# A change to a kernel

A Trainium2 kernel in raw Bass. Each change is traced through the code before it is run; then its result is given, and at the end why.

## The inputs

From the reference program:

~~~python
D_MODEL = 1024
BATCH = 1
SEQ = 256
DEPTH = 2
HEAD_DIM = 64
ROPE_THETA = 10000.0
RET_HEADS = 4
RET_DK = 64
RET_DV = 64
RET_CHUNK = 128
SWA_Q_HEADS = 6
SWA_KV_HEADS = 2
SWA_WINDOW = 128
SWA_BLOCK = 128
MLA_HEADS = 6
MLA_Q_RANK = 384
MLA_KV_RANK = 256
MLA_NOPE = 64
MLA_ROPE = 32
MLA_V = 64
MLA_BLOCK = 128
RET_W = RET_HEADS * RET_DV
SWA_W = SWA_Q_HEADS * HEAD_DIM
MLA_W = MLA_HEADS * MLA_V
D_MIX = RET_W + SWA_W + MLA_W
IN_SIZES = (
    RET_HEADS * RET_DK,
    RET_HEADS * RET_DK,
    RET_W,
    RET_W,
    SWA_Q_HEADS * HEAD_DIM,
    SWA_KV_HEADS * HEAD_DIM,
    SWA_KV_HEADS * HEAD_DIM,
    MLA_Q_RANK,
    MLA_KV_RANK,
    MLA_ROPE,
)
IN_COLS = sum(IN_SIZES)
N_EXPERTS = 16
N_GROUPS = 4
EXPERTS_PER_GROUP = N_EXPERTS // N_GROUPS
TOP_K = 2
D_EXPERT = 256
DEEPNORM_ALPHA = (2 * DEPTH) ** 0.25
DEEPNORM_BETA = (8 * DEPTH) ** -0.25
LN_EPS = 1e-5
RMS_EPS = 1e-6
NEG_INF = -1e30
DEPTH_2 = 1
N_ATTN_HEADS = 8
ATTN_WIDTH = N_ATTN_HEADS * HEAD_DIM
def setup_inputs(seed=0):
    out = dict(first_inputs(seed))
    for name, value in second_inputs(seed + 1).items():
        if name != "x":
            out[name + "_2"] = value
    return out
def setup_inputs(seed=0):
    import zlib
    import numpy as np
    out = dict(_drawn_inputs(seed))
    spreads = {}
    factors = {'ret_gn_w': 8.0,
     'swa_sinks': 8.0,
     'mla_q_norm_w': 5.343,
     'mla_kv_norm_w': 5.265,
     'norm1_g_2': 4.31,
     'conv_b_2': 6.33,
     'b_rg_2': 38.221,
     'b_ig_2': 32.626,
     'q_norm_g_2': 8.0,
     'k_norm_g_2': 8.0,
     'norm2_g_2': 9.439}
    for name, (base, spread) in spreads.items():
        noise = np.random.default_rng([zlib.crc32(name.encode()), seed]).standard_normal(out[name].shape)
        drawn = base * np.exp(spread * noise) if base else spread * noise
        out[name] = __import__('jax').numpy.asarray(drawn.astype(out[name].dtype))
    for name, factor in factors.items():
        out[name] = (out[name] * factor).astype(out[name].dtype)
    return out
~~~

## The kernel

This version passes the check below. Parts that the changes do not touch are left out, as marked.

~~~python
from contextlib import ExitStack
import numpy as np
import concourse.bass as bass
from concourse import mybir
P = 128
SEQ, D, NL = 256, 1024, 2
T = SEQ // P
KD = D // P
HD = 64
RET_H, SWA_H, SWA_KV, MLA_H = 4, 6, 2, 6
Q_RANK, KV_RANK, NOPE, ROPE_D, MLA_VD = 384, 256, 64, 32, 64
DQ = NOPE + ROPE_D
# ... lines 13 to 16 left out
ST_H, CONV, D_FF, LRU_W = 8, 4, 4096, 512
FF_CHUNK = 256
N_CHUNK = D_FF // FF_CHUNK
ST_GROUP = 4
C_MLA = (RET_H + SWA_H) * HD // P
ALPHA = float((2 * NL) ** 0.25)
# ... lines 23 to 57 left out
FINAL_JOBS = [
    ("n1T0", 0), ("n1T1", 1), ("n1T2", 2), ("n1T3", 3),
    ("q0", 6), ("q1", 7), ("k0", 5), ("k1", 4),
    ("ssq0", 0), ("ssq1", 1), ("ssq2", 2), ("ssq3", 3),
    ("xl0", 0), ("z0", 6), ("z1", 7), ("z2", 5), ("z3", 4), ("xl1", 1), ("gl0", 2),
    ("sfx0", 3), ("sfx1", 0), ("sfx2", 1), ("sfx3", 2),
    ("z4", 6), ("z5", 7), ("z6", 5), ("z7", 4), ("gl1", 0),
    ("rg0", 1), ("rg1", 2), ("ig0", 3), ("ig1", 0), ("v0", 6),
    ("sfx4", 7), ("sfx5", 5), ("sfx6", 4), ("sfx7", 7), ("v1", 1),
    ("att0", 2), ("att1", 3),
    ("out0", 0), ("out1", 1), ("out2", 6), ("out3", 4),
    ("n2T0", 2), ("n2T1", 3), ("n2T2", 7), ("n2T3", 5),
    ("m0", 0), ("m1", 1), ("m2", 2), ("m3", 3),
    ("ff0", 6), ("ff1", 7),
]
# ... lines 73 to 79 left out
REPEATED = {"gu0": N_UNIT // 2, "gu1": N_UNIT // 2, "hT": N_UNIT, "sa0": 3, "sa1": 3,
            "ff0": N_CHUNK // 2, "ff1": N_CHUNK // 2}
# ... lines 82 to 156 left out
    for name, bank in jobs:
# ... lines 158 to 160 left out
def tables():
    pos = np.arange(SEQ, dtype=np.float32)
    row = np.arange(P)
    def rope_table(dim, first_row):
        half = dim // 2
        inv = (10000.0 ** (-np.arange(0, dim, 2, dtype=np.float32) / np.float32(dim))).astype(np.float32)
        ang = (pos[None, :] * inv[(row - first_row) % half][:, None]).astype(np.float32)
        sign = np.where((row - first_row) % dim < half, -1.0, 1.0)[:, None]
# ... lines 169 to 208 left out
class Link:
    def __init__(self, eng, sem, start=0):
        self.eng, self.sem, self.start, self.n = eng, sem, start, 0
    def note(self, ins):
        ins.then_inc(self.sem, 1)
        self.n += 1
    def __call__(self, ins):
        self.note(ins)
        self.eng.wait_ge(self.sem, self.start + self.n)
def build(nc, a, out):
    ctx = ExitStack()
    with ctx:
        def sb(name, shape):
            return ctx.enter_context(nc.sbuf_tensor(name, shape, F32))
        def sem(name):
            return ctx.enter_context(nc.semaphore(name))
# ... lines 225 to 233 left out
        LNB = sb("LNB", [P, 2, D])
# ... lines 235 to 327 left out
        st_qT, st_kT, st_v = ar.take(4, SEQ), ar.take(4, SEQ), ar.take(T, 512)
# ... lines 329 to 331 left out
        xn = LNB[:, :, :]
# ... lines 333 to 338 left out
        stS = tb("decay").rearrange("p (h c) -> p h c", h=ST_GROUP)
# ... lines 340 to 379 left out
        def free(name, l, m=0):
            bank, n = count_of(name, l)
            return psum_read[bank], n + m + 1
        def full(name, l, m=0):
            bank, n = count_of(name, l)
            return psum_full[bank], n + m + 1
        def read(name, l, m=0):
            bank, n = count_of(name, l)
            return psum_read[bank], n + m + 2
        def bank(name):
            return psum[(in_layer if name in in_layer else in_final)[name][0]]
        def made(name):
            return psum_full[(in_layer if name in in_layer else in_final)[name][0]], 1
        def took(name):
            return psum_read[(in_layer if name in in_layer else in_final)[name][0]], 1
# ... lines 395 to 429 left out
        dve_moe, dve_fin, act_fin = sem("dve_moe"), sem("dve_fin"), sem("act_fin")
        proj_in = [sem(f"proj_in{s}") for s in range(2)]
        proj_high, proj_low = ([sem(f"proj_{n}{s}") for s in range(3)] for n in ("high", "low"))
        rms_rooted, rms_rows = sem("rms_rooted"), sem("rms_rows")
        qk_squared, qk_rstd_ok = sem("qk_squared"), sem("qk_rstd_ok")
        bd_zero, pad_zero, conv_done = sem("bd_zero"), sem("pad_zero"), sem("conv_done")
# ... lines 436 to 441 stand in the diff
        ff_used, relu_done, stored = sem("ff_used"), sem("relu_done"), sem("stored")
        def token(t):
            return slice(t * P, (t + 1) * P)
# ... lines 445 to 447 left out
        def unit(m):
            return m + 1
# ... lines 450 to 488 left out
        def _(sp):
            for t in range(T):
                sp.dma_start(X[:, t, :], a["x"][0, t * P:(t + 1) * P, :]).then_inc(x_in[t], 16)
            for l in range(NL):
                w = a["w_in"][bass.ds(l, 1)].rearrange("o (p k) n -> p (o k) n", k=KD)
                sp.wait_ge(raw_free, l + 1)
                for half, landed in enumerate((raw0_in, raw0b_in)):
                    part = slice(half * KD // 2, (half + 1) * KD // 2)
# ... lines 497 to 544 left out
            for p, col in enumerate(PROJ_PAIRS):
                if p < 2:
                    sp.wait_ge(*rested(BLOCK_AT["BD"[p], LAST_RANK, PER_GRP - 1], NL - 1))
                else:
                    u = 2 * p - 3
                    sp.wait_ge(proj_low[u % 3], u // 3 + 1)
                s = proj_slot(2 * p)
                sp.dma_start(w_gu[s], w2[:, :, col:col + 512]).then_inc(proj_in[s], 16)
            wo = a["w_out_2"][0].rearrange("(c p) n -> p c n", p=P)
            sp.wait_ge(*full("gl1", NL))
            sp.dma_start(w_out[:, 0:4, :], wo[:, 0:4, :]).then_inc(wout_in, 16)
            sp.dma_start(w_out[:, 4:6, :], wo[:, 4:6, :]).then_inc(wout2_in, 16)
            sp.wait_ge(*full("v1", NL))
            sp.dma_start(w_out[:, 6:KD, :], wo[:, 6:KD, :]).then_inc(wout2_in, 16)
            def load_up(c, s):
                sp.dma_start(w_gu[s][:, :, 0:FF_CHUNK], a["w_up_2"][0].rearrange("(p k) n -> p k n", k=KD)[
                    :, :, bass.ds(c * FF_CHUNK, FF_CHUNK)]).then_inc(up_in[s], 16)
            def load_ff_down(c, s):
                sp.dma_start(w_dn[s], a["w_down_2"][0].rearrange("(g c p) n -> g p c n", c=2, p=P)[
                    bass.ds(c, 1)].rearrange("g p c n -> p (g c) n")).then_inc(down_in[s], 16)
# ... lines 565 to 567 left out
            def next_ff_up(m, s):
                sp.wait_ge(low_made[s], unit(m - 1))
                load_up(2 * m + s, s)
            def next_ff_down(m, s):
                sp.wait_ge(low_made[2 + s], unit(m - 1))
# ... lines 573 to 575 left out
            with sp.Fori(1, N_CHUNK // 2 - 1) as m:
# ... lines 577 to 579 left out
            for s in range(2):
                next_ff_down(N_CHUNK // 2 - 1, s)
            o = out.rearrange("o (t p) d -> p (o t) d", p=P)
            for t in range(T):
                sp.wait_ge(*read(f"m{2 * t}", NL))
                sp.wait_ge(*read(f"m{2 * t + 1}", NL))
# ... lines 586 to 588 left out
        def _(pool):
# ... lines 590 to 592 left out
            for l in range(NL):
# ... lines 594 to 631 left out
            with nc.allow_non_contiguous_dma(reason="small vectors"):
                for n, name in enumerate(("w_rg_2", "w_ig_2")):
                    for half in range(2):
                        pool.dma_start(w_bd[half * HD:(half + 1) * HD, n, :, half * HD:(half + 1) * HD],
                                       a[name][0].rearrange("(c h) i o -> h i c o", h=2)[half]).then_inc(bd_in, 16)
# ... lines 637 to 651 left out
            def mask_soft(h):
                pool.wait_ge(soft, h + 1)
                v = stS[:, h % ST_GROUP, :].rearrange("p (b c) -> p b c", c=P)[:, 0:3:2, :]
# ... lines 655 to 659 left out
            for h in range(ST_GROUP):
                mask_soft(h)
            for h in range(ST_GROUP):
                mask_weights(h)
            for h in range(ST_GROUP, ST_H):
                mask_soft(h)
            for h in range(ST_GROUP, ST_H):
                mask_weights(h)
        @block.scalar
        def _(act):
# ... lines 670 to 683 left out
            def high_up(slot, raw):
                nc.scalar.copy(WH_up[slot], raw).then_inc(high_made[slot], 1)
            def high_down(slot, s, loaded, n):
                act.wait_ge(loaded[s], n * 16)
                nc.scalar.copy(WH_dn[slot], w_dn[s]).then_inc(high_made[slot], 1)
            def high_proj(u):
# ... lines 690 to 692 left out
                if u < 2:
                    act.wait_ge(*(rested, done_with)[u](BLOCK_AT["D", LAST_RANK, PER_GRP - 3], NL - 1))
                elif u == 2:
                    act.wait_ge(*full("y3", NL - 1))
                else:
                    act.wait_ge(*full(PROJ_JOBS[u - 3], NL))
                nc.scalar.copy(PH[u % 3][:, :, :], raw_proj(u)).then_inc(proj_high[u % 3], 1)
# ... lines 700 to 711 left out
            def first_part_high(l):
                act.wait_ge(raw0_in, (l + 1) * 16)
                nc.scalar.copy(QH[0][:, FIRST_PART, 0:256], w_gate[0][:, FIRST_PART, :]).then_inc(first_high, 1)
            def second_part_high(l):
                act.wait_ge(raw0b_in, (l + 1) * 16)
                nc.scalar.copy(QH[0][:, SECOND_PART, 0:256], w_gate[0][:, SECOND_PART, :]).then_inc(unit_high[0], 1)
            for l in range(NL):
                def high_unit(u):
# ... lines 720 to 727 left out
                    for rows, cols, raw in unit_parts(u):
                        ins = nc.scalar.copy(as_raw(QH[u % 3][:, rows, cols], raw), raw)
                    ins.then_inc(unit_high[u % 3], 1)
                def high_block(*key):
# ... lines 732 to 736 left out
                    nc.scalar.copy(BH[pair_of(b)][:, :], raw[b % N_RAW]).then_inc(blk_high[pair_of(b)], 1)
                def high_x(n):
                    act.wait_ge(*full(f"xT{n}", l))
                    nc.scalar.copy(XTH[:, 2 * n:2 * n + 2, :], bank(f"xT{n}")[:, :]).then_inc(xt_high, 1)
# ... lines 741 to 759 left out
                nc.scalar.copy(swa_v, bank("swa_v")[:, 0:T * P]).then_inc(*took("swa_v"))
                high_unit(6)
                act.wait_ge(*full("ret_q", l))
                nc.scalar.copy(ret_qT, bank("ret_q")[:, :]).then_inc(*took("ret_q"))
                high_unit(7)
                act.wait_ge(*full("ret_k", l))
                nc.scalar.copy(ret_kT, bank("ret_k")[:, :]).then_inc(*took("ret_k"))
# ... lines 767 to 769 left out
                if l == 0:
                    nc.scalar.copy(before_r[:, :], tb("before"))
                    nc.scalar.copy(ones_r[:, :], ones).then_inc(counts_in, 1)
# ... lines 773 to 783 left out
                nc.scalar.copy(swa_kT, bank("swa_q2k")[:, SEQ:2 * SEQ]).then_inc(*took("swa_q2k"))
                for t in range(T):
                    act.wait_ge(*full(f"ret_vg{t}", l))
                    nc.scalar.copy(ret_v[:, t, :], bank(f"ret_vg{t}")[:, 0:256])
                    nc.scalar.activation(ret_g[:, t, :], bank(f"ret_vg{t}")[:, 256:512], ACT.Silu).then_inc(*took(f"ret_vg{t}"))
                act.wait_ge(*full("mla_kr", l))
                nc.scalar.copy(mla_kT[turn, :, :], spread(bank("mla_kr")[turn, 0:SEQ], 1, [P - NOPE, MLA_H, SEQ])).then_inc(*took("mla_kr"))
                exp_and_ln()
                softmax_exp("swa", l, swa_p1, swa_p0, 1.0)
                for n in range(3):
                    act.wait_ge(*full(f"mla_k{n}", l))
                    nc.scalar.copy(mla_kT[0:NOPE, 2 * n:2 * n + 2, :], bank(f"mla_k{n}")[0:NOPE, :]).then_inc(*took(f"mla_k{n}"))
                for t in range(T):
                    act.wait_ge(*full(f"mla_v{t}", l))
                    nc.scalar.copy(mla_v[:, t, :], bank(f"mla_v{t}")[:, 0:MLA_H * MLA_VD]).then_inc(*took(f"mla_v{t}"))
                act.wait_ge(ret_roped, (l + 1) * 2)
                act.wait_ge(wout_in, (l + 1) * 4 * 16)
                def high_out(c):
                    part = slice(2 * c, 2 * c + 2)
                    nc.scalar.copy(OUT_H[:, part, :], out_raw.rearrange("p (c n) -> p c n", c=KD)[:, part, :]).then_inc(out_high, 1)
                for c in OUT_ORDER[:3]:
                    high_out(c)
                for h in range(0, 6, 2):
                    act.wait_ge(*full(f"swa_pT{h}", l))
                    nc.scalar.copy(swa_pT[:, h, :], bank(f"swa_pT{h}")[:, 0:3 * P]).then_inc(*took(f"swa_pT{h}"))
                act.wait_ge(*full("swa_o0", l))
                nc.scalar.copy(ATT_H[:, 2:4, :], bank("swa_o0")[:, :]).then_inc(att_high, 1)
                act.wait_ge(*full("swa_o1", l))
                nc.scalar.copy(ATT_H[:, 4, :], bank("swa_o1")[:, 0:SEQ]).then_inc(att_high, 1)
# ... lines 813 to 823 left out
                nc.scalar.copy(ATT_H[:, 0:2, :], bank("ret_oT")[:, :]).then_inc(att_high, 1)
                for h in range(0, 6, 2):
                    act.wait_ge(*full(f"mla_pT{h}", l))
                    nc.scalar.copy(mla_pT[:, h, :], bank(f"mla_pT{h}")[:, 0:3 * P]).then_inc(*took(f"mla_pT{h}"))
                act.wait_ge(*full("mla_o0", l))
                nc.scalar.copy(ATT_H[:, 5:7, :], bank("mla_o0")[:, :]).then_inc(att_high, 1)
                act.wait_ge(*full("mla_o1", l))
                nc.scalar.copy(ATT_H[:, 7, :], bank("mla_o1")[:, 0:SEQ]).then_inc(att_high, 1)
                deviations(l, 0)
                def high_rows(t):
                    act.wait_ge(x1_ready, l * T + t + 1)
                    nc.scalar.copy(X1H[:, t, :], X[:, t, :]).then_inc(rows_high, 1)
                def features_of(n):
                    act.wait_ge(*full(f"x1T{n}", l))
                    nc.scalar.copy(XT[:, 4 * (n % 2):4 * (n % 2) + 4, token(n // 2)], bank(f"x1T{n}")[:, :]).then_inc(*took(f"x1T{n}"))
# ... lines 839 to 845 left out
                def selection_T(n):
                    act.wait_ge(*full(f"selT{n}", l))
                    nc.scalar.copy(SELT[:, n * 512:(n + 1) * 512], bank(f"selT{n}")[:, :]).then_inc(*took(f"selT{n}"))
                for k in range(KD):
                    act.wait_ge(*full(f"ga{k}", l))
                    nc.scalar.copy(XSA[:, 0, k, :], bank(f"ga{k}")[:, 0:2 * P]).then_inc(gathered, 1)
                selection_T(0)
                for k in range(KD):
                    act.wait_ge(*full(f"gb{k}", l))
                    nc.scalar.copy(XSC[:, k, :], bank(f"gb{k}")[:, 2 * P:2 * P + SMALL_W]).then_inc(small_gathered, 1)
                    nc.scalar.copy(XSB[:, :, 0, k, :], bank(f"gb{k}")[:, 0:2 * P].rearrange("p (g q) -> p g q", g=2)).then_inc(gathered, 1)
# ... lines 857 to 864 left out
                def hidden_high(n):
                    act.wait_ge(*full("hT", l, n))
                    if STEPS[n][0] == SMALL:
                        nc.scalar.copy(small_hid[n % 2], bank("hT")[:, 0:P]).then_inc(*took("hT"))
                    else:
                        nc.scalar.copy(HTH[n % 2][:, :], bank("hT")[:, 0:2 * P]).then_inc(hid_high, 1)
                def slot_high(slot):
                    jobs, m = SLOT_JOBS[slot]
                    for half, job in enumerate(jobs):
                        act.wait_ge(*full(job, l, m))
                        dst = YC[:, 0, :] if slot == SMALL else Y[slot][:, 0, half * 512:(half + 1) * 512]
                        nc.scalar.copy(dst, bank(job)[:, :]).then_inc(y_high, 1)
# ... lines 877 to 887 left out
                if l == NL - 1:
# ... lines 889 to 892 left out
                if l + 1 < NL:
# ... lines 894 to 896 left out
            link = Link(act, act_fin)
            def rms_rows_of(n):
                for t in range(T):
                    r, half = rss[:, t:t + 1], rss_half[:, t:t + 1]
                    if n == 0:
                        act.wait_ge(x_ready, NL * T + t + 1)
                        link(nc.scalar.activation(square_out[n], X[:, t, :], ACT.Square, scale=D ** -0.5, accum_out=r))
                        link(nc.scalar.activation(r, r, ACT.Ln, bias=tb("rms_eps")))
                    else:
                        act.wait_ge(*read(f"out{2 * t}", NL))
                        link(nc.scalar.activation(square_out[n][:, 0:512], X[:, t, 0:512], ACT.Square, scale=D ** -0.5, accum_out=half))
                        link(nc.scalar.activation(half, half, ACT.Identity, bias=tb("rms_eps")))
                        act.wait_ge(*read(f"out{2 * t + 1}", NL))
                        link(nc.scalar.activation(square_out[n][:, 0:512], X[:, t, 512:D], ACT.Square, scale=D ** -0.5, accum_out=r))
                        link(nc.scalar.activation(r, r, ACT.Ln, bias=half))
# ... lines 912 to 914 left out
            def high_features(prefix, gain):
                for n in range(4):
                    act.wait_ge(*full(f"{prefix}{n}", NL))
# ... lines 918 to 925 left out
            for n, name in enumerate(("q0", "q1", "k0", "k1")):
                act.wait_ge(*full(name, NL))
# ... lines 928 to 930 left out
            for n in range(4):
                act.wait_ge(*full(f"ssq{n}", NL))
                nc.scalar.activation(qk_rstd[:, n, :], bank(f"ssq{n}")[:, :], ACT.Ln, bias=tb("rms_eps"), scale=1.0 / HD
                                     ).then_inc(*took(f"ssq{n}"))
            for n in range(4):
                act.wait_ge(*read(f"ssq{n}", NL))
                nc.scalar.activation(qk_rstd[:, n, :], qk_rstd[:, n, :], ACT.Exp, scale=-0.5).then_inc(qk_rstd_ok, 1)
            high_proj(6)
            def recurrent_input(n):
                job = f"xl{n}"
                act.wait_ge(*full(job, NL))
# ... lines 942 to 944 left out
                nc.scalar.copy(xl_pad[:, 2 * n:2 * n + 2, CONV - 1:], bank(job)[:, :].rearrange("p (a b) -> p a b", b=SEQ)
                               ).then_inc(*took(job))
            def gate_input(n):
                act.wait_ge(*full(f"gl{n}", NL))
                nc.scalar.copy(glT[:, 2 * n:2 * n + 2, :], bank(f"gl{n}")[:, :]).then_inc(*took(f"gl{n}"))
            def copy_values(t):
                act.wait_ge(*full(f"v{t}", NL))
                nc.scalar.copy(st_v[:, t, :], bank(f"v{t}")[:, :]).then_inc(*took(f"v{t}"))
            def softplus_rests(heads):
                for h in heads:
                    act.wait_ge(*full(f"z{h}", NL))
# ... lines 956 to 962 left out
            def weight_part(h):
                act.wait_ge(*read(f"sfx{h}", NL))
# ... lines 965 to 968 left out
            softplus_rests(range(ST_GROUP))
            recurrent_input(1)
            high_proj(8)
            act.wait_ge(*read("k1", NL))
            gate_input(0)
            high_proj(9)
            for h in range(ST_GROUP):
                weight_part(h)
            softplus_rests(range(ST_GROUP, ST_H))
            gate_input(1)
            for n, (dst, b) in enumerate(((rgT, brg), (igT, big))):
                for c in range(4):
                    name = ("rg0", "rg1", "ig0", "ig1")[2 * n + c // 2]
                    if c % 2 == 0:
                        act.wait_ge(*full(name, NL))
# ... lines 984 to 989 left out
            nc.scalar.activation(lruT, rgT, ACT.Tanh, scale=-1.0).then_inc(lru_at, 1)
            act.wait_ge(gel_in, 1)
            nc.scalar.activation(gel, gel, ACT.Tanh, scale=float(np.sqrt(2.0 / np.pi))).then_inc(gel_t, 1)
# ... lines 993 to 1001 stand in the diff
            exp_and_ln()
            def high_chunk(s, n):
                act.wait_ge(up_in[s], n * 16)
# ... lines 1005 to 1010 left out
            high_features("n2T", n2g)
            def chunk_step(m, s, first=False, more_up=True, more_down=True):
                c = 2 * m + s
                if not first:
                    act.wait_ge(hid_ready, hidden(c - 2))
                act.wait_ge(*full(f"ff{s}", NL, m))
                nc.scalar.activation(sig[s], bank(f"ff{s}")[:, :], ACT.Relu).then_inc(relu_done, 1)
                if more_up:
                    high_chunk(s, m + 2)
                if more_down:
                    if not first:
                        act.wait_ge(ff_used, c)
                    high_down(3 - s, 1 - s, down_in, m + s + 1)
            chunk_step(0, 0, first=True)
            with act.Fori(1, N_CHUNK // 2 - 1) as m:
                chunk_step(m - 1, 1)
                chunk_step(m, 0)
            chunk_step(N_CHUNK // 2 - 2, 1)
            chunk_step(N_CHUNK // 2 - 1, 0, more_up=False)
            chunk_step(N_CHUNK // 2 - 1, 1, more_up=False, more_down=False)
        @block.tensor
        def _(pe):
            def product(dst, pairs, first=True, last=True):
                for n, (lhsT, rhs) in enumerate(pairs):
                    ins = nc.tensor.matmul(dst, lhsT, rhs, start=first and n == 0, stop=last and n == len(pairs) - 1)
                return ins
# ... lines 1037 to 1046 left out
            def split_product(dst, slot, cols):
                parts = split_features(slot, cols)
                for k in range(KD):
                    ins = product(dst, parts[3 * k:3 * k + 3], k == 0, k == KD - 1)
# ... lines 1051 to 1064 left out
            def split_down(slot, n, s, names, l, first, last):
# ... lines 1066 to 1071 left out
                ins = product(bank(names[n])[:, :], parts, first, last)
# ... lines 1073 to 1079 left out
            def transpose_rows(prefix, src, l, ready, n_ready, spare, n_warm):
                for t in range(T):
                    keep_warm(spare, l, n_warm[t])
                    pe.wait_ge(ready, n_ready + (t + 1))
                    for n in range(4):
                        name = f"{prefix}{n}"
                        if t == 0:
                            pe.wait_ge(*free(name, l))
                        for k in (2 * n, 2 * n + 1):
                            c = (k % 2) * SEQ + t * P
                            ins = nc.tensor.transpose(bank(name)[:, c:c + P], src[:, t, k:D:KD], ident)
                        if t == T - 1:
                            ins.then_inc(*made(name))
            def tile_of(name, n, w=SEQ):
                return bank(name)[:, n * w:(n + 1) * w]
# ... lines 1095 to 1101 left out
            def weighted_values(dst, v0, v1, pT):
                nc.tensor.matmul(dst, v0, pT[:, 0:2 * P], start=True, stop=False)
                return nc.tensor.matmul(dst[:, P:2 * P], v1, pT[:, 2 * P:3 * P], start=False, stop=True)
# ... lines 1105 to 1107 left out
            def scores(name, kq, l):
                for n in range(3):
                    job = f"{name}_s1_{n}"
                    pe.wait_ge(*free(job, l))
                    for h in (2 * n, 2 * n + 1):
# ... lines 1113 to 1116 left out
                        ins = nc.tensor.matmul(tile_of(job, h % 2), qT[:, P:2 * P], kT, start=True, stop=True)
                    ins.then_inc(*made(job))
                for n, heads in enumerate((range(4), range(4, 6))):
                    job = f"{name}_s0_{n}"
                    pe.wait_ge(*free(job, l))
                    for h in heads:
# ... lines 1123 to 1126 left out
                        ins = nc.tensor.matmul(tile_of(job, h % 4, P), qT[:, 0:P], kT[:, 0:P], start=True, stop=True)
                    ins.then_inc(*made(job))
            pe.wait_ge(ident_in, 16)
            for l in range(NL):
                transpose_rows("xT", X, l, x_ready, l * T, "lat0", (17, 5) if l else (0, 0))
                def split_tile(dst, u, c0):
                    for k in range(KD):
                        high, low = (w[u % 3][:, k, c0:c0 + P] for w in (QH, QL))
                        ins = product(dst, [(high, XTH[:, k, :]), (high, XTL[:, k, :]), (low, XTH[:, k, :])], k == 0, k == KD - 1)
                    return ins
                def split_rows(dst, u, t, w):
                    high, low = (q[u % 3][:, :, 0:w] for q in (QH, QL))
                    return product(dst, [pair for k in range(KD) for pair in (
# ... lines 1140 to 1154 left out
                def project(u):
# ... lines 1156 to 1159 left out
                    if u:
                        split_tile(tile_of(job, 0), u, 0)
                    else:
                        first_product(tile_of(job, 0), QH[0][:, :, 0:P], QL[0][:, :, 0:P], rows_high, first_unit_low,
                                      lambda n: pe.wait_ge(*read(f"xT{n}", l)))
                    split_tile(tile_of(job, 1), u, HD if job == "lat2" else P).then_inc(*made(job))
# ... lines 1166 to 1171 left out
                for t in range(T):
                    ins = split_rows(tile_of("swa_v", t, P), 3, t, P)
# ... lines 1174 to 1179 left out
                product(tile_of("lat_ssq", 0), [(ones, lat_sq[:, c, :]) for c in range(3)])
                product(tile_of("lat_ssq", 1), [(ones, lat_sq[:, c, :]) for c in (3, 4)]).then_inc(*made("lat_ssq"))
                project(6)
                project(7)
                for t in range(T):
                    pe.wait_ge(*free(f"ret_vg{t}", l))
                    for u in (8, 9):
                        unit_ready(u)
                        ins = split_rows(tile_of(f"ret_vg{t}", u - 8), u, t, 256)
# ... lines 1189 to 1204 left out
                for n in range(3):
                    pe.wait_ge(*free(f"mla_q{n}", l))
                    pe.wait_ge(*read("lat2", l))
                    for h in (2 * n, 2 * n + 1):
                        ins = product(tile_of(f"mla_q{n}", h % 2), [(w_uq[:, c, h, :], lat_n[:, c, :]) for c in range(3)])
# ... lines 1210 to 1285 left out
                def features_of(t):
                    pe.wait_ge(x1_ready, l * T + t + 1)
                    for n in (2 * t, 2 * t + 1):
                        job = f"x1T{n}"
                        pe.wait_ge(*free(job, l))
                        for k in range(4):
                            ins = nc.tensor.transpose(tile_of(job, k, P), X[:, t, 4 * (n % 2) + k:D:KD], ident)
                        ins.then_inc(*made(job))
                def router_part(t, half):
                    pe.wait_ge(*read(f"x1T{2 * t + half}", l))
                    return product(tile_of("router", t, N_EXP), [(XT[:, k, token(t)], router[:, k, :])
                                                                 for k in range(4 * half, 4 * half + 4)], half == 0, half == 1)
# ... lines 1298 to 1303 left out
                for half in range(2):
                    ins = router_part(1, half)
# ... lines 1306 to 1319 left out
                def gather(dst, k, cols):
                    return product(dst, [pair for t in range(T) for pair in (
                        (X1H[:, t, k * P:(k + 1) * P], SEL[:, t, cols]), (X1L[:, t, k * P:(k + 1) * P], SEL[:, t, cols]))])
                def selection_T(n, block, i):
                    return nc.tensor.transpose(tile_of(f"selT{n}", block, P), SEL[:, i % 2, (i // 2) * P:(i // 2 + 1) * P].bitcast(F32), ident)
                def slot_gates(g):
                    at = 2 * P + g * PER_GRP
                    return product(bank("selT2")[:, at:at + PER_GRP], [
# ... lines 1328 to 1349 left out
                def unit_up(n):
# ... lines 1351 to 1356 left out
                    for part, kind in enumerate("AB"):
# ... lines 1358 to 1364 left out
                        for k in range(KD // 2):
# ... lines 1366 to 1373 left out
                            else:
                                xh, xl = (XSA[:, x, kk, slot * P:(slot + 1) * P] if slot < 2 else XSB[:, slot - 2, x, kk, :]
                                          for x in range(2))
                                ins = product(bank(job)[:, :], [(xh, high[:, k, :]), (xh, low[:, k, :]), (xl, high[:, k, :])], first, end)
# ... lines 1378 to 1380 left out
                def hidden_T(n):
                    pe.wait_ge(*free("hT", l, n))
                    pe.wait_ge(*read(f"gu{n % 2}", l, n // 2))
                    for c in range(1 if STEPS[n][0] == SMALL else 2):
                        ins = nc.tensor.transpose(tile_of("hT", c, P), hsig[n % 2][:, c * P:(c + 1) * P], ident)
                    ins.then_inc(*made("hT"))
                def unit_down(n):
# ... lines 1388 to 1395 left out
                    if slot == SMALL:
                        rows = raw[b % N_RAW].rearrange("p (c h n) -> p c h n", c=2, h=2)
                        for c in range(2):
                            for half in range(2):
                                ins = nc.tensor.matmul(bank("sc")[half * HD:(half + 1) * HD, :], small_hid[n % 2][:, c * HD:(c + 1) * HD],
                                                       rows[:, c, half], start=first and c == 0, stop=end and c == 1)
                        if end:
                            ins.then_inc(*made("sc"))
                    else:
                        high, low = (w[pair_of(b)][:, :].rearrange("p (c n) -> p c n", c=2) for w in (BH, BL))
                        for half, job in enumerate(jobs):
                            cols, parts = slice(half * 512, (half + 1) * 512), []
# ... lines 1408 to 1410 left out
                            ins = product(bank(job)[:, :], parts, first, end)
# ... lines 1412 to 1415 left out
                def scatter(n, slots, first=False, last=False):
                    t, half = n // 2, n % 2
                    pairs = []
                    for g in slots:
                        to = SELT[:, g * SEQ + t * P:g * SEQ + (t + 1) * P]
                        if g == SMALL:
                            part = slice(half * HD, (half + 1) * HD)
                            pairs += [(to[part, :], YC[part, x, :]) for x in range(2)]
                        else:
                            pairs += [(to, Y[g][:, x, half * 512:(half + 1) * 512]) for x in range(2)]
                    ins = product(bank(f"y{n}")[:, :], pairs, first, last)
# ... lines 1427 to 1454 left out
            l = NL
            transpose_rows("n1T", xn, l, rms_rows, 0, "q0", (30, 2))
# ... lines 1457 to 1459 left out
            def rows_high(which, n):
                pe.wait_ge(xt_high, (NL + which) * 4 + n + 1)
            def project(u):
# ... lines 1463 to 1468 left out
                for c in range(2):
                    if u == 0 and c == 0:
                        first_product(tile_of(job, 0), PH[0][:, :, 0:P], PL[0][:, :, 0:P], lambda n: rows_high(0, n),
                                      lambda k: unit_ready(0) if k == 0 else None, lambda n: pe.wait_ge(*read(f"n1T{n}", l)))
                        continue
                    for k in range(KD):
                        high, low = (w[u % 3][:, k, c * P:(c + 1) * P] for w in (PH, PL))
                        ins = product(tile_of(job, c), [(high, XTH[:, k, :]), (high, XTL[:, k, :]), (low, XTH[:, k, :])],
                                      k == 0, k == KD - 1)
                ins.then_inc(*made(job))
            def gates():
                pe.wait_ge(bd_in, 64)
                pe.wait_ge(conv_done, 2)
                for n, pre in enumerate(("rg", "ig")):
                    for c in range(4):
# ... lines 1484 to 1486 left out
                        ins = nc.tensor.matmul(tile_of(job, c % 2), w_bd[:, n, c, :], conv_u[:, c, :], start=True, stop=True)
                        if c % 2 == 1:
                            ins.then_inc(*made(job))
            def head_sums(n):
                pe.wait_ge(*free(f"ssq{n}", l))
                pe.wait_ge(qk_squared, n + 1)
                nc.tensor.matmul(bank(f"ssq{n}")[:, :], tb("half_ones"), qk_sq[:, n, :], start=True, stop=True
                                 ).then_inc(*made(f"ssq{n}"))
            def values(t):
                pe.wait_ge(*free(f"v{t}", l))
                for u in (8, 9):
                    unit_ready(u)
# ... lines 1499 to 1504 stand in the diff
                pe.wait_ge(*free(job, l))
                key_major_scores(bank(job), st_kT[part, h // 2, :], st_qT[part, h // 2, :]).then_inc(*made(job))
            def suffix_of(h):
                job = f"sfx{h}"
                pe.wait_ge(*free(job, l))
                pe.wait_ge(masked_sp, h + 1)
                later, s = tb("later"), stS[:, h % ST_GROUP, :]
# ... lines 1512 to 1515 left out
            def out_part(n, chunks, first, last):
                ins = product(bank(f"out{n}")[:, :], [
                    ((XT if k < 4 else lruH)[:, k % 4, token(n // 2)], w_out[:, k, (n % 2) * 512:(n % 2 + 1) * 512])
                    for k in chunks], first, last)
                if last:
                    ins.then_inc(*made(f"out{n}"))
# ... lines 1522 to 1528 left out
            for h in range(ST_GROUP):
# ... lines 1530 to 1532 left out
            for h in range(ST_GROUP):
                suffix_of(h)
            for h in range(ST_GROUP, ST_H):
                z_of(h)
            project(7)
            gates()
            values(0)
# ... lines 1540 to 1548 stand in the diff
                pe.wait_ge(w_masked, h + 1)
                dst = tile_of(job, (h // 2) % 2)[(h % 2) * HD:(h % 2 + 1) * HD, :]
# ... lines 1551 to 1567 stand in the diff
                pe.wait_ge(*free(f"ff{s}", l, m))
                for c in range(2):
                    ins = split_product(tile_of(f"ff{s}", c), s, slice(c * P, (c + 1) * P))
                ins.then_inc(*made(f"ff{s}"))
            def first_chunk_up():
                pe.wait_ge(high_made[0], unit(0))
                pe.wait_ge(*free("ff0", l))
                first_product(tile_of("ff0", 0), WH_up[0][:, :, 0:P], WL_up[0][:, :, 0:P], lambda n: rows_high(1, n),
                              lambda k: pe.wait_ge(low_made[0], unit(0)) if k == 0 else None, lambda n: pe.wait_ge(*read(f"n2T{n}", l)))
                split_product(tile_of("ff0", 1), 0, slice(P, 2 * P)).then_inc(*made("ff0"))
            def chunk_down(m, s, first=False, last=False):
                pe.wait_ge(low_made[2 + s], unit(m))
# ... lines 1580 to 1587 left out
            with pe.Fori(1, N_CHUNK // 2) as m:
# ... lines 1589 to 1592 left out
            chunk_down(N_CHUNK // 2 - 1, 1, last=True)
        @block.vector
        def _(dve):
            v = nc.vector
            def layer_norm(l, link, which, jobs, loaded, done):
                base = l * 4 + (which - 1) * T
                def summed(t):
                    for half in range(2):
                        job = jobs[2 * t + half]
                        part = X[:, t, half * 512:(half + 1) * 512]
                        dve.wait_ge(*full(job, l))
                        ins = v.scalar_tensor_tensor(part, part, ALPHA, bank(job)[:, :], ALU.mult, ALU.add,
                                                     accum_out=row_sum[:, t, half:half + 1]).then_inc(*took(job))
                    for half in range(2):
                        dve.wait_ge(*read(jobs[2 * t + half], l))
# ... lines 1608 to 1637 left out
            def softmax_maxima(name, l, link, p1, p0, scale, between=None):
# ... lines 1639 to 1641 left out
                if between:
                    between()
# ... lines 1644 to 1672 left out
            def low_down(slot, s, n):
                dve.wait_ge(high_made[slot], n)
                v.tensor_tensor(WL_dn[slot], w_dn[s], WH_dn[slot].bitcast(F32), ALU.subtract).then_inc(low_made[slot], 1)
# ... lines 1676 to 1682 left out
            v.memset(marks[:, 9 + 2 * T + 1 + NL:10 + 2 * T + 1 + NL], 0.0).then_inc(raw_free, 1)
# ... lines 1684 to 1686 left out
            for l in range(NL):
                link = Link(dve, dve_link, l * DVE_LINKS)
# ... lines 1689 to 1772 left out
                for half in range(2):
                    at = N_GRP * P + half * SMALL_W
# ... lines 1775 to 1861 left out
                def slot_low(slot):
# ... lines 1863 to 1865 left out
                    for half, job in enumerate(jobs):
                        dve.wait_ge(y_high, l * (2 * N_SLOT - 1) + n + half + 1)
                        y = YC[:, :, :] if slot == SMALL else Y[slot][:, :, half * 512:(half + 1) * 512]
# ... lines 1869 to 1883 left out
                if l == NL - 1:
# ... lines 1885 to 1890 left out
            l = NL
            link = Link(dve, dve_fin)
            dve.wait_ge(final_in, 14 * 16)
            v.memset(xl_pad[:, :, 0:CONV - 1], 0.0).then_inc(pad_zero, 1)
            v.tensor_scalar(qg2, qg2, HD ** -0.5, None, ALU.mult)
# ... lines 1896 to 1905 stand in the diff
                    for k in (2 * n, 2 * n + 1):
                        ins = v.scalar_tensor_tensor(XTL[:, k, :], bank(f"{prefix}{n}")[:, (k % 2) * SEQ:(k % 2 + 1) * SEQ],
                                                     gain[:, k:k + 1], XTH[:, k, :].bitcast(F32), ALU.mult, ALU.subtract)
                    ins.then_inc(*took(f"{prefix}{n}"))
            scale_rows(0)
# ... lines 1911 to 1940 left out
            def soft_parts(h):
                z = bank(f"z{h}")[:, 0:3 * P]
                dve.wait_ge(log1pd, h + 1)
                v.scalar_tensor_tensor(stS[:, h % ST_GROUP, :], z, 0.0, stW[:, h, :], ALU.max, ALU.add).then_inc(soft, 1)
# ... lines 1945 to 1953 left out
            for h in range(ST_GROUP):
                soft_parts(h)
            low_proj(8)
            for h in range(ST_GROUP):
# ... lines 1958 to 1960 left out
            for h in range(ST_GROUP, ST_H):
# ... lines 1962 to 1975 left out
            for h in range(ST_GROUP, ST_H):
# ... lines 1977 to 1989 left out
            def add_rows(prefix, tiles=range(4)):
                for n in tiles:
                    job, part = f"{prefix}{n}", X[:, n // 2, (n % 2) * 512:(n % 2 + 1) * 512]
                    dve.wait_ge(*full(job, l))
                    v.tensor_tensor(part, part, bank(job)[:, :], ALU.add).then_inc(*took(job))
# ... lines 1995 to 2012 stand in the diff
            mlp = Link(dve, dve_moe, 2 * (N_CHUNK // 2 - 1))
            for s in range(2):
                chunk_step(mlp, N_CHUNK // 2 - 1, s, more_up=False)
            add_rows("m")
# ... lines 2017 to 2032 left out
~~~

## The check

Each version is built for the chip and then run in the instruction-level simulator with its race detector on. The run must end, and the outputs must be finite and agree with the reference within bounds. A version can fail by a data race, a semaphore race, a deadlock, NaN or inf, wrong values, a read of memory that it has not written, or a refusal by the build. The simulator fills memory that was never written with NaN and refuses most reads of bytes that still belong to an earlier tile. The race detector takes semaphore waits and drains, with what follows from them, as order. Queue order serves between TensorE's matmuls and transposes, except in the row-tile case below; on another engine it does not order a compute instruction's write after an earlier compute instruction's read, whatever the distance. It also counts as data races, when nothing orders them, two engines on one PSUM bank and 32-partition quadrant, reads included; two matmuls from different row tiles of one tiling mode into one bank and quadrant; and two Pool instructions in which different Q7 cores both read or both write the same 16 partitions, the cores being counted from each operand's start partition. A wait on an engine's compute instruction covers its earlier compute instructions. Most reads of SBUF or PSUM bytes last written under another tensor's name are refused, padding included.

## Change 1, to the kernel above

~~~diff
--- before.py
+++ after.py
@@ -436,6 +436,7 @@
         consts2 = sem("consts2")
         log1pd, soft, masked_sp = sem("log1pd"), sem("soft"), sem("masked_sp")
         wexp, w_masked = sem("wexp"), sem("w_masked")
+        first_values, first_values_read = sem("first_values"), sem("first_values_read")
         lru_la, lru_at, lru_m2, lru_sq, gel_in, gel_t, lru_mix, sp_lam = (
             sem(n) for n in ("lru_la", "lru_at", "lru_m2", "lru_sq", "gel_in", "gel_t", "lru_mix", "sp_lam"))
         up_in, down_in = [sem(f"up_in{s}") for s in range(2)], [sem(f"down_in{s}") for s in range(2)]
@@ -993,9 +994,12 @@
             copy_values(0)
             for h in range(ST_GROUP, ST_H):
                 weight_part(h)
+            act.wait_ge(first_values, 1)
+            nc.scalar.copy(st_v[:, 1, 0:256], bank("v1")[:, 0:256]).then_inc(first_values_read, 1)
             act.wait_ge(lru_m2, 1)
             nc.scalar.activation(lruT, lruT, ACT.Sqrt).then_inc(lru_sq, 1)
-            copy_values(1)
+            act.wait_ge(*full("v1", NL))
+            nc.scalar.copy(st_v[:, 1, 256:512], bank("v1")[:, 256:512]).then_inc(*took("v1"))
             for n in range(2):
                 act.wait_ge(*full(f"att{n}", NL))
                 nc.scalar.copy(XT[:, 2 * n:2 * n + 2, :], bank(f"att{n}")[:, :]).then_inc(*took(f"att{n}"))
@@ -1499,6 +1503,8 @@
                     ins = product(tile_of(f"v{t}", u - 8), [pair for k in range(KD) for pair in (
                         (XTH[:, k, token(t)], PH[u % 3][:, k, :]), (XTH[:, k, token(t)], PL[u % 3][:, k, :]),
                         (XTL[:, k, token(t)], PH[u % 3][:, k, :]))])
+                    if t == 1 and u == 8:
+                        ins.then_inc(first_values, 1)
                 ins.then_inc(*made(f"v{t}"))
             def z_of(h):
                 job, part = f"z{h}", slice((h % 2) * HD, (h % 2 + 1) * HD)
@@ -1540,9 +1546,11 @@
             for h in range(ST_GROUP, ST_H):
                 suffix_of(h)
             values(1)
-            for t in range(T):
-                pe.wait_ge(*read(f"v{t}", l))
+            pe.wait_ge(*read("v0", l))
+            pe.wait_ge(first_values_read, 1)
             for h in range(ST_H):
+                if h == ST_GROUP:
+                    pe.wait_ge(*read("v1", l))
                 job = f"att{h // 4}"
                 if h % 4 == 0:
                     pe.wait_ge(*free(job, l))
@@ -1551,17 +1559,20 @@
                 ins = weighted_values(dst, st_v[:, 0, h * HD:(h + 1) * HD], st_v[:, 1, h * HD:(h + 1) * HD], stW[:, h, :])
                 if h % 4 == 3:
                     ins.then_inc(*made(job))
-            pe.wait_ge(*read("att0", l))
-            pe.wait_ge(*read("att1", l))
             pe.wait_ge(wout_in, (4 * NL + 1) * 16)
             for n in range(4):
                 pe.wait_ge(*free(f"out{n}", l))
-                out_part(n, range(4), True, False)
+                if n == 0:
+                    pe.wait_ge(*read("att0", l))
+                out_part(n, range(2), True, False)
+                if n == 0:
+                    pe.wait_ge(*read("att1", l))
+                out_part(n, range(2, 4), False, False)
             pe.wait_ge(wout2_in, 2 * 16)
             pe.wait_ge(lru_mix, 1)
             for n in range(4):
                 out_part(n, range(4, KD), False, True)
-            transpose_rows("n2T", xn, l, rms_rows, T, "ff0", (6, 4))
+            transpose_rows("n2T", xn, l, rms_rows, T, "ff0", (0, 8))
             keep_warm("ff0", l, 2)
             def chunk_up(m, s):
                 pe.wait_ge(low_made[s], unit(m))
@@ -1896,10 +1907,12 @@
             v.tensor_scalar(brg, brg, 0.5, None, ALU.mult)
             v.tensor_scalar(big, big, 0.5, None, ALU.mult)
             v.scalar_tensor_tensor(sp_e, lam, -1.0, lam, ALU.mult, ALU.min).then_inc(consts2, 1)
-            def scale_rows(n):
+            def scale_rows(n, between=None):
                 for t in range(T):
                     dve.wait_ge(rms_rooted, n * T + t + 1)
                     v.tensor_scalar(xn[:, t, :], X[:, t, :], rss[:, t:t + 1], None, ALU.mult).then_inc(rms_rows, 1)
+                    if between and t == 0:
+                        between()
             def low_features(prefix, gain, which):
                 for n in range(4):
                     dve.wait_ge(xt_high, (NL + which) * 4 + n + 1)
@@ -1995,18 +2008,23 @@
             dve.wait_ge(*full("att1", l))
             for s in range(2):
                 low_up(s, w_gate[s], unit(0))
-            add_rows("out")
-            scale_rows(1)
+            low_down(2, 0, unit(0))
+            add_rows("out", range(3))
+            scale_rows(1, lambda: add_rows("out", range(3, 4)))
             low_features("n2T", n2g, 1)
-            def chunk_step(mlp, m, s, more_up=True):
+            def chunk_step(mlp, m, s, more_up=True, more_down=True):
                 dve.wait_ge(relu_done, 2 * m + s + 1)
                 v.tensor_tensor(sig[s], sig[s], bank(f"ff{s}")[:, :], ALU.mult).then_inc(*took(f"ff{s}"))
                 dve.wait_ge(*read(f"ff{s}", l, m))
                 split_hidden(mlp, s)
                 if more_up:
                     low_up(s, w_gate[s], unit(m + 1))
-                low_down(2 + s, s, unit(m))
-            with dve.Fori(0, N_CHUNK // 2 - 1) as m:
+                if more_down:
+                    low_down(2 + s, s, unit(m))
+            mlp = Link(dve, dve_moe)
+            for s in range(2):
+                chunk_step(mlp, 0, s, more_down=s == 1)
+            with dve.Fori(1, N_CHUNK // 2 - 1) as m:
                 mlp = Link(dve, dve_moe, 2 * m)
                 for s in range(2):
                     chunk_step(mlp, m, s)
~~~

### Trace

1. The diff, in order.
- New semaphores `first_values` and `first_values_read`.
- ScalarE: `copy_values(1)` becomes two copies of 256 columns of `bank("v1")` into `st_v[:, 1, ...]`. The first waits on `first_values`, the second on `full("v1")`.
- TensorE `values`: the u == 8 product of t = 1 increments `first_values`.
- TensorE `att` loop: waits on `read("v0")` and `first_values_read`, and on `read("v1")` only at h = 4.
- TensorE out projection: the `att0` and `att1` waits move into n = 0, and chunks 0 to 3 are issued as 0,1 then 2,3. The warm counts become (0, 8).
- VectorE: `scale_rows` takes `between`; `low_down(2, 0, unit(0))` moves forward; `add_rows("out")` is split 3 + 1; trip 0 of the MLP is peeled and the loop starts at 1.

2. New semaphores. Each is raised once: `first_values` by the last matmul of u = 8 with t = 1, and `first_values_read` by the first ScalarE copy. `values` is called as `values(0)` and `values(1)`, and the guard `t == 1 and u == 8` fires only in the second call. Each is waited at 1. One increment meets one wait, so there is no semaphore race. The total semaphore count grows by two; the rest of the list is partly left out.

3. Geometry of `v1`. `FINAL_JOBS` gives `("v1", 1)`, bank 1. `tile_of(name, n, w=SEQ)` gives columns n*256:(n+1)*256. Thus u = 8 writes columns 0:256 and u = 9 writes columns 256:512. 512 fp32 are 2 KiB, exactly one bank. The lhsT is `XTH[:, k, token(t)]` with 128 columns, so the output covers 128 partitions, all four quadrants.

4. TensorE order in `values(1)`. It runs `free("v1")`, `unit_ready(8)`, 24 matmuls into columns 0:256 with the last raising `first_values` to 1, then `unit_ready(9)`, 24 matmuls into columns 256:512, the last raising `made("v1")`. The added increment does not hold TensorE.

5. ScalarE order: four `weight_part` calls, `wait_ge(first_values, 1)`, a read of `bank("v1")[:, 0:256]`, then the increment of `first_values_read`. Can this read stand beside the u = 9 matmuls? The bytes are disjoint: columns 0:256 against 256:512. The bank is the same and so are the quadrants.
The Trainium skill's PSUM page says that a TensorE write and a ScalarE read on one bank and quadrant collide even at disjoint columns. The stated check counts the same pair as a data race.

6. Does anything order the pair in either direction? For the read to follow u = 9, ScalarE would need a wait on `full("v1")`. That wait is two instructions later, in front of the second copy. For u = 9 to follow the read, TensorE would need `first_values_read`. Its only wait is `pe.wait_ge(first_values_read, 1)`, placed after `values(1)` has returned.
Could `unit_ready(9)` order it? Its body is left out, but `values(0)` already passed the same call with the same unit. At that point ScalarE had not reached the first copy, since `copy_values(0)` precedes it and waits for `full("v0")`, raised after `unit_ready(9)`. A repeated condition already met there holds nothing back.
Could earlier ScalarE work delay the read past u = 9? `weight_part(h)` waits on `read(f"sfx{h}")`, and all the `sfx` jobs are issued before `values(1)`. None names a u = 9 matmul. The pair is unordered both ways.

7. The old code for this place: `copy_values(1)` waited on `full(f"v{t}")`, raised by the last matmul of u = 9, so the whole bank was finished before the read. The new early copy drops exactly that wait for its half.

8. The bytes themselves. Does the `start` flag of u = 9 harm the finished u = 8 sums? The first matmul of u = 9 clears the written bits of bank 1, not the data, and u = 8 has no more additions to make. The values stay.
The `att` loop at h = 0 to 3 reads `st_v[:, 1, 0:256]`, covered by `first_values_read`. At h = 4 it reads from column 256, covered by `read("v1")`. Values close.

9. Out projection. Heads 0 to 3 fill `att0` and become XT chunks 0,1; heads 4 to 7 fill `att1` and chunks 2,3. At n = 0 `read("att0")` precedes `range(2)` and `read("att1")` precedes `range(2, 4)`. Later n follow on the same engine. Flags per bank: start on `range(2)`, no start on `range(2, 4)`, stop on chunks 4 to 7. Chunks 0 to 3 are not double counted.

10. Rows. VectorE adds out0, out1, out2, scales t = 0 once `rms_rooted` reaches 3, then adds out3 and scales t = 1. ScalarE's t = 0 statistic needs `read` of out0 and out1 only, and t = 1 needs out2 and out3. No cycle arises: out3 is added before the wait for t = 1. The warm matmuls use `ff0`, bank 6, the bank of out2, which VectorE adds before scaling t = 0. The body of `keep_warm` is left out.

11. MLP peel. `low_down(2, 0, unit(0))` waits `high_made[2] >= 1`. ScalarE's printed `chunk_step(0, 0)` makes slot 3, and (m-1, 1) makes slot 2 for unit 1 on, so unit 0 of slot 2 must come from the left-out lines before `high_features("n2T")`.
Trip 0: s = 0 skips, s = 1 runs `low_down(3, 1, 1)`. Looped trips m = 1 to 6 use `Link` start 2*m, and the tail uses 14. If `split_hidden` links once, as the unchanged bases imply, trip 0 leaves 2, trip 1 starts at 2, and trip 6 leaves 14. Counts close.

12. Weighing. The waits for values, out, rows and the MLP close on printed lines, apart from left-out bodies. The ScalarE read of bank 1 beside TensorE's u = 9 writes to bank 1 has no order at all, and it comes before the out projection and the MLP. The forecast is a data race in the form of a PSUM bank conflict on `v1`.

Verdict before the run: it fails with a data race (chance of passing: 4 in 100).

### Result

The version failed with a data race.

~~~text
PsumBankConflict: PSUM bank conflict (core 0): Activation READ(bank1) and the earlier PE WRITE(bank1) both use PSUM bank 1, partitions 0-31, and nothing orders them: the earlier instruction is PE instruction #3838 and engine Activation is only synchronized with PE instructions through #3819.
Prior Instruction I-6965 :  PE Matmult out=[dt.float32@bank1_set+256:[[512, 128], [1, 256]]] in=[dt.float32r@PH0_59_set+1536:[[2048, 128], [1, 256]], dt.float32r@XTH_57_set+1664:[[2048, 128], [1, 128]]] start_tensor_calc=False stop_tensor_calc=False tile_size=(128, 128) tile_position=(0, 0) 
Current Instruction I-2172 : ACT TensorCopy wait:S[first_values]>=1 out=[dt.float32@AC_set+2560:[[10240, 128], [1, 256]]] in=[dt.float32@bank1_set:[[512, 128], [1, 256]]]  update:S[first_values_read]++1
~~~

## Trying a fix

Steps 5 and 6 found this: the PE write at `bank1_set+256` is a u = 9 product, and the ACT read waits only for `first_values`. A whole-bank wait, `full("v1")`, is needed before the first copy; making TensorE wait instead would stall its second half.

~~~diff
--- before.py
+++ after.py
@@ -437,5 +437,5 @@
         log1pd, soft, masked_sp = sem("log1pd"), sem("soft"), sem("masked_sp")
         wexp, w_masked = sem("wexp"), sem("w_masked")
-        first_values, first_values_read = sem("first_values"), sem("first_values_read")
+        first_values_read = sem("first_values_read")
         lru_la, lru_at, lru_m2, lru_sq, gel_in, gel_t, lru_mix, sp_lam = (
             sem(n) for n in ("lru_la", "lru_at", "lru_m2", "lru_sq", "gel_in", "gel_t", "lru_mix", "sp_lam"))
@@ -995,9 +995,8 @@
             for h in range(ST_GROUP, ST_H):
                 weight_part(h)
-            act.wait_ge(first_values, 1)
+            act.wait_ge(*full("v1", NL))
             nc.scalar.copy(st_v[:, 1, 0:256], bank("v1")[:, 0:256]).then_inc(first_values_read, 1)
             act.wait_ge(lru_m2, 1)
             nc.scalar.activation(lruT, lruT, ACT.Sqrt).then_inc(lru_sq, 1)
-            act.wait_ge(*full("v1", NL))
             nc.scalar.copy(st_v[:, 1, 256:512], bank("v1")[:, 256:512]).then_inc(*took("v1"))
             for n in range(2):
@@ -1504,6 +1503,4 @@
                         (XTH[:, k, token(t)], PH[u % 3][:, k, :]), (XTH[:, k, token(t)], PL[u % 3][:, k, :]),
                         (XTL[:, k, token(t)], PH[u % 3][:, k, :]))])
-                    if t == 1 and u == 8:
-                        ins.then_inc(first_values, 1)
                 ins.then_inc(*made(f"v{t}"))
             def z_of(h):
~~~

Both copies now follow the last u = 9 matmul, and `out1`, the next job in bank 1, waits for the second copy. Heads 0 to 3 still need only `first_values_read`, so the split survives; they write bank 2 while ScalarE reads bank 1. TensorE raises `made("v1")` without waiting for the copy, so no cycle arises. The remaining risk is the early `low_down(2, 0, unit(0))`, whose buffers and ScalarE partner are in left-out lines. Chance of passing: 77 in 100.

The patched version passed the check.

The run confirms the cure: with `act.wait_ge(*full("v1", NL))` before the first copy, no ScalarE read of bank 1 meets the u = 9 product. It was not run on a chip. Given up are the `first_values` signal and the first copy's overlap with that product; of the two copies of `v1`, heads 0 to 3 wait only for the first, beside their other waits such as `read("v0")` and `w_masked`, so they may still start before the second. The early `low_down` and the MLP peel passed along with the patch, not tested alone.

## Why change 1 failed

The deciding rule, in the check's text and the Trainium skill's PSUM page, counts bank and quadrant, not bytes. Before the change, `copy_values(1)` waited on `full("v1")`, so both products were finished before ScalarE touched the bank.

A chip could be harmed too. The skill page measures TensorE writes against ScalarE reads at disjoint columns raising the collision error, with wrong data read. Whether these two overlap in time on a chip was not measured.

The trace in hindsight. The forecast before the first run was right, and steps 5 and 6 decided it. Step 6 argued about `unit_ready(9)`, whose body is left out; the message settles that doubt, since the u = 9 write came before the read in the run, so it did not wait for it, and Activation was ordered only through #3819.

Step 10 rested on the left-out `keep_warm`, and step 11 on left-out lines for slot 2 and on an assumed single link in `split_hidden`. The patched version leaves those places as the change made them, so its pass supports them in the simulator. No second fault was named.

To carry over. When a change lets one engine access the finished part of a PSUM bank early, check that waits order that access against every access another engine may still make to that bank and quadrant, reads included; disjoint columns do not separate them.
